# Start-up of the first layer: order in which the x blocks are turned and split, and in which the lower bounds are computed

A Trainium2 kernel in Tile, reviewed for correctness before it was run.

## The reference

~~~python
import math
import jax, jax.numpy as jnp
from jax import lax
import numpy as np
D_MODEL = 1024
BATCH = 1
SEQ = 1024
DEPTH = 2
N_A_LAYERS = DEPTH // 2
N_B_LAYERS = DEPTH - N_A_LAYERS
HG_HEADS = 8
HG_DIM = D_MODEL // HG_HEADS
HG_CHUNK = 32
SW_Q_HEADS = 16
SW_KV_HEADS = 4
SW_HEAD_DIM = D_MODEL // SW_Q_HEADS
SW_GROUP = SW_Q_HEADS // SW_KV_HEADS
SW_WINDOW = 128
REL_BUCKETS = 32
REL_MAX_DIST = 128
FFN_DIM = 2816
CONV_WIDTH = 3
ALPHA = (2.0 * DEPTH) ** 0.25
BETA = (8.0 * DEPTH) ** -0.25
LN_EPS = 1e-5
RMS_EPS = 1e-6
kernel_name = "yoco_hgrn2_swa_sink_convffn"
def layer_norm(x, g, b):
    xf = x.astype(jnp.float32)
    mu = xf.mean(-1, keepdims=True)
    var = jnp.square(xf - mu).mean(-1, keepdims=True)
    y = (xf - mu) * lax.rsqrt(var + LN_EPS) * g.astype(jnp.float32) + b.astype(jnp.float32)
    return y.astype(x.dtype)
def hgrn2_chunkwise(q, k, v, log_f):
    B, S, H, Dk = q.shape
    Dv = v.shape[-1]
    n = S // HG_CHUNK
    def chunks(a):
        return a.reshape(B, n, HG_CHUNK, H, a.shape[-1]).transpose(1, 0, 3, 2, 4)
    qc, kc, vc = chunks(q), chunks(k), chunks(v)
    bc = jnp.cumsum(chunks(log_f), axis=3)
    causal = jnp.tril(jnp.ones((HG_CHUNK, HG_CHUNK), dtype=bool))[:, :, None]
    def step(state, inp):
        q_, k_, v_, b_ = inp
        o_inter = jnp.einsum('bhtk,bhkv->bhtv', q_ * jnp.exp(b_), state)
        diff = b_[:, :, :, None, :] - b_[:, :, None, :, :]
        decay = jnp.where(causal, jnp.exp(jnp.minimum(diff, 0.0)), 0.0)
        scores = jnp.einsum('bhtsk,bhsk->bhts', q_[:, :, :, None, :] * decay, k_)
        o = o_inter + jnp.einsum('bhts,bhsv->bhtv', scores, v_)
        b_last = b_[:, :, -1, :]
        k_dec = k_ * jnp.exp(b_last[:, :, None, :] - b_)
        state = jnp.exp(b_last)[..., None] * state + jnp.einsum('bhsk,bhsv->bhkv', k_dec, v_)
        return state, o
    state0 = jnp.zeros((B, H, Dk, Dv), jnp.float32)
    _, o = lax.scan(step, state0, (qc, kc, vc, bc))
    return o.transpose(1, 0, 3, 2, 4).reshape(B, S, H, Dv)
def hgrn2_mixer(h, w_in, lower_bound, g_norm_w, w_out):
    B, S, D = h.shape
    q, f, i, g = jnp.split(h @ w_in, 4, axis=-1)
    def heads(a):
        return a.reshape(B, S, HG_HEADS, HG_DIM).astype(jnp.float32)
    lb = lower_bound.astype(jnp.float32).reshape(HG_HEADS, HG_DIM)
    fg = lb + (1.0 - lb) * jax.nn.sigmoid(heads(f))
    o = hgrn2_chunkwise(jax.nn.silu(heads(q)), 1.0 - fg, heads(i), jnp.log(fg))
    o = o * lax.rsqrt(jnp.mean(jnp.square(o), -1, keepdims=True) + RMS_EPS)
    o = o * g_norm_w.astype(jnp.float32) * jax.nn.silu(heads(g))
    return o.reshape(B, S, D).astype(h.dtype) @ w_out
def t5_causal_bucket(dist):
    exact = REL_BUCKETS // 2
    d = jnp.maximum(dist, 1).astype(jnp.float32)
    log_b = exact + (jnp.log(d / exact) / math.log(REL_MAX_DIST / exact)
                     * (REL_BUCKETS - exact)).astype(jnp.int32)
    return jnp.where(dist < exact, dist, jnp.minimum(log_b, REL_BUCKETS - 1))
def banded_bias_and_mask(rel_table, n_blocks):
    t = jnp.arange(SW_WINDOW)[:, None] + SW_WINDOW
    s = jnp.arange(2 * SW_WINDOW)[None, :]
    dist = t - s
    bias = rel_table[t5_causal_bucket(jnp.maximum(dist, 0))].transpose(2, 0, 1)
    band = (dist >= 0) & (dist < SW_WINDOW)
    has_prev = (jnp.arange(n_blocks) > 0)[:, None, None]
    mask = band[None] & (has_prev | (s >= SW_WINDOW)[None])
    return bias, mask
def swa_sink_mixer(h, k, v, w_q, sinks, bias, mask, w_out):
    B, S, D = h.shape
    nb = S // SW_WINDOW
    q = (h @ w_q).reshape(B, nb, SW_WINDOW, SW_KV_HEADS, SW_GROUP, SW_HEAD_DIM)
    def with_prev(a):
        ab = a.reshape(B, nb, SW_WINDOW, SW_KV_HEADS, SW_HEAD_DIM)
        prev = jnp.pad(ab, ((0, 0), (1, 0), (0, 0), (0, 0), (0, 0)))[:, :-1]
        return jnp.concatenate([prev, ab], axis=2)
    kk, vv = with_prev(k), with_prev(v)
    scale = SW_HEAD_DIM ** -0.5
    logits = jnp.einsum('bntgrd,bnsgd->bngrts', q, kk).astype(jnp.float32) * scale
    logits = logits + bias.astype(jnp.float32).reshape(SW_KV_HEADS, SW_GROUP, SW_WINDOW, 2 * SW_WINDOW)
    logits = jnp.where(mask[None, :, None, None], logits, -jnp.inf)
    sink = sinks.astype(jnp.float32).reshape(1, 1, SW_KV_HEADS, SW_GROUP, 1)
    m = jnp.maximum(logits.max(-1), sink)
    p = jnp.exp(logits - m[..., None])
    denom = p.sum(-1) + jnp.exp(sink - m)
    o = jnp.einsum('bngrts,bnsgd->bntgrd', p, vv.astype(jnp.float32))
    o = o / jnp.moveaxis(denom, -1, 2)[..., None]
    return o.reshape(B, S, D).astype(h.dtype) @ w_out
def conv_ffn(h, w_in, conv_w, conv_b, w_out):
    u = h @ w_in
    C = u.shape[-1]
    u = lax.conv_general_dilated(u, conv_w[:, None, :], window_strides=(1,),
                                 padding=[(CONV_WIDTH - 1, 0)],
                                 dimension_numbers=('NWC', 'WIO', 'NWC'),
                                 feature_group_count=C) + conv_b
    a, b = jnp.split(u, 2, axis=-1)
    return (jax.nn.silu(a) * b) @ w_out
def setup_inputs(seed: int = 0) -> dict:
    key = jax.random.key(seed)
    ks = jax.random.split(key, 24)
    D, F = D_MODEL, FFN_DIM
    kv_dim = SW_KV_HEADS * SW_HEAD_DIM
    nrm = jax.random.normal
    x = nrm(ks[0], (BATCH, SEQ, D), jnp.float32)
    hgrn_w_in = nrm(ks[1], (N_A_LAYERS, D, 4 * D), jnp.float32) * D ** -0.5
    hgrn_w_in = hgrn_w_in.at[..., 2 * D:3 * D].multiply(BETA)
    hgrn_lb_logits = nrm(ks[2], (N_A_LAYERS + 1, D), jnp.float32) * 0.5
    hgrn_gnorm_w = 1.0 + 0.02 * nrm(ks[3], (N_A_LAYERS, HG_DIM), jnp.float32)
    hgrn_w_out = nrm(ks[4], (N_A_LAYERS, D, D), jnp.float32) * D ** -0.5 * BETA
    swa_w_q = nrm(ks[5], (N_B_LAYERS, D, D), jnp.float32) * D ** -0.5
    swa_sinks = nrm(ks[6], (N_B_LAYERS, SW_Q_HEADS), jnp.float32) * 0.5
    swa_w_out = nrm(ks[7], (N_B_LAYERS, D, D), jnp.float32) * D ** -0.5 * BETA
    shared_w_kv = nrm(ks[8], (D, 2 * kv_dim), jnp.float32) * D ** -0.5
    shared_w_kv = shared_w_kv.at[:, kv_dim:].multiply(BETA)
    rel_bias = nrm(ks[9], (REL_BUCKETS, SW_Q_HEADS), jnp.float32) * 0.5
    ffn_w_in = nrm(ks[10], (DEPTH, D, 2 * F), jnp.float32) * D ** -0.5 * BETA
    ffn_conv_w = nrm(ks[11], (DEPTH, CONV_WIDTH, 2 * F), jnp.float32) * CONV_WIDTH ** -0.5
    ffn_conv_b = nrm(ks[12], (DEPTH, 2 * F), jnp.float32) * 0.02
    ffn_w_out = nrm(ks[13], (DEPTH, F, D), jnp.float32) * F ** -0.5 * BETA
    ln_mix_g = 1.0 + 0.02 * nrm(ks[14], (DEPTH, D), jnp.float32)
    ln_mix_b = 0.02 * nrm(ks[15], (DEPTH, D), jnp.float32)
    ln_ffn_g = 1.0 + 0.02 * nrm(ks[16], (DEPTH, D), jnp.float32)
    ln_ffn_b = 0.02 * nrm(ks[17], (DEPTH, D), jnp.float32)
    return {"x": x, "hgrn_w_in": hgrn_w_in, "hgrn_lb_logits": hgrn_lb_logits,
            "hgrn_gnorm_w": hgrn_gnorm_w, "hgrn_w_out": hgrn_w_out,
            "swa_w_q": swa_w_q, "swa_sinks": swa_sinks, "swa_w_out": swa_w_out,
            "shared_w_kv": shared_w_kv, "rel_bias": rel_bias,
            "ffn_w_in": ffn_w_in, "ffn_conv_w": ffn_conv_w, "ffn_conv_b": ffn_conv_b,
            "ffn_w_out": ffn_w_out, "ln_mix_g": ln_mix_g, "ln_mix_b": ln_mix_b,
            "ln_ffn_g": ln_ffn_g, "ln_ffn_b": ln_ffn_b}
def reference(x, hgrn_w_in, hgrn_lb_logits, hgrn_gnorm_w, hgrn_w_out,
              swa_w_q, swa_sinks, swa_w_out, shared_w_kv, rel_bias,
              ffn_w_in, ffn_conv_w, ffn_conv_b, ffn_w_out,
              ln_mix_g, ln_mix_b, ln_ffn_g, ln_ffn_b):
    B, S, D = x.shape
    n_blocks = S // SW_WINDOW
    lower_bounds = jnp.cumsum(jax.nn.softmax(hgrn_lb_logits.astype(jnp.float32), axis=0), axis=0)
    bias, mask = banded_bias_and_mask(rel_bias, n_blocks)
    h = x
    k_shared = v_shared = None
    for layer in range(DEPTH):
        if layer < N_A_LAYERS:
            mix = hgrn2_mixer(h, hgrn_w_in[layer], lower_bounds[layer],
                              hgrn_gnorm_w[layer], hgrn_w_out[layer])
        else:
            j = layer - N_A_LAYERS
            mix = swa_sink_mixer(h, k_shared, v_shared, swa_w_q[j], swa_sinks[j],
                                 bias, mask, swa_w_out[j])
        h = layer_norm(ALPHA * h + mix, ln_mix_g[layer], ln_mix_b[layer])
        ff = conv_ffn(h, ffn_w_in[layer], ffn_conv_w[layer], ffn_conv_b[layer], ffn_w_out[layer])
        h = layer_norm(ALPHA * h + ff, ln_ffn_g[layer], ln_ffn_b[layer])
        if layer == N_A_LAYERS - 1:
            k_flat, v_flat = jnp.split(h @ shared_w_kv, 2, axis=-1)
            k_shared = k_flat.reshape(B, S, SW_KV_HEADS, SW_HEAD_DIM)
            v_shared = v_flat.reshape(B, S, SW_KV_HEADS, SW_HEAD_DIM)
    return h
_drawn_inputs = setup_inputs
def setup_inputs(seed=0):
    import zlib
    import numpy as np
    out = dict(_drawn_inputs(seed))
    spreads = {}
    factors = {'hgrn_lb_logits': 4.483,
     'hgrn_gnorm_w': 25.717,
     'swa_sinks': 37.944,
     'rel_bias': 4.733,
     'ffn_conv_b': 8.0}
    for name, (base, spread) in spreads.items():
        noise = np.random.default_rng([zlib.crc32(name.encode()), seed]).standard_normal(out[name].shape)
        drawn = base * np.exp(spread * noise) if base else spread * noise
        out[name] = __import__('jax').numpy.asarray(drawn.astype(out[name].dtype))
    for name, factor in factors.items():
        out[name] = (out[name] * factor).astype(out[name].dtype)
    return out
~~~

## The kernel before

This version passed the check below.

Parts that the change does not touch are left out, as marked.

~~~python
from contextlib import ExitStack, nullcontext
import numpy as np
import concourse.bass as bass
import concourse.tile as tile
from concourse import mybir
from concourse._compat import with_exitstack
from concourse.masks import make_identity
F32 = mybir.dt.float32
F32R = mybir.dt.float32r
U8 = mybir.dt.uint8
AF = mybir.ActivationFunctionType
ALU = mybir.AluOpType
P = 128
S = 1024
D = 1024
NB = S // P
KC = D // P
BL = 32
NH = 8
FF = 2816
NF = FF // P
ALPHA = float(4.0 ** 0.25)
LN_EPS = 1e-5
RMS_EPS = 1e-6
FAR = 3.0e38
BUCKETS = (list(range(16)) + [16] * 3 + [17] * 2 + [18] * 3 + [19] * 3 + [20] * 4 + [21] * 4
# ... lines 27 to 45 left out
class Order:
# ... lines 47 to 53 left out
    def behind(self, us, least):
        return max(self.v - self.t + us, least)
    def spawn(self, gen, delay=0.0):
        task = [self.t + delay, gen]
        self.chains.append(task)
# ... lines 59 to 66 left out
    def later(self, delay, make):
        def one():
            make()
            yield 0.0
        return self.spawn(one(), delay)
    def tick(self):
        for task in sorted(self.chains, key=lambda k: k[0]):
            if task[0] <= self.t:
                self.step(task)
        while self.fill and self.v < self.t + 1.5 and self.fill():
            pass
    def finish(self, tasks):
        for task in tasks:
            while task[1] is not None:
                self.step(task)
@with_exitstack
def trunk(ctx: ExitStack, tc: tile.TileContext, a: dict, out: bass.AP):
    nc = tc.nc
    PS = bass.MemoryType.PSUM
    od = Order()
    EN = mybir.EngineType
    cp = ctx.enter_context(tc.tile_pool(name="cp", bufs=1))
    sm = ctx.enter_context(tc.tile_pool(name="sm", bufs=2))
    sp = ctx.enter_context(tc.tile_pool(name="sp", bufs=1))
    mmp = ctx.enter_context(tc.tile_pool(name="mmp", bufs=4, space=PS))
    axp = ctx.enter_context(tc.tile_pool(name="axp", bufs=2, space=PS))
    drp = ctx.enter_context(tc.tile_pool(name="drp", bufs=1, space=bass.MemoryType.DRAM))
    ident = cp.tile([P, P], F32, name="ident")
    nhalf = cp.tile([P, 1], F32, name="nhalf")
    par = cp.tile([P, 17], F32, name="par")
    cwt = cp.tile([P, 2, 4, 2 * NF], F32, name="cwt")
    lbt = cp.tile([P, 2, NH], F32, name="lbt")
    msk = cp.tile([P, 7 * BL + P], U8, name="msk")
    edge = cp.tile([P, 120], F32, name="edge")
    T = cp.tile([P, 2, KC, S], F32R, name="T")
    Y = cp.tile([P, 8, D], F32, name="Y")
    HL = cp.tile([P, 12, 1024], F32R, name="HL")
    rim = sp.tile([P, 32], F32, name="rim")
    h2d = drp.tile([P, 8, D], F32, name="h2d")
    ynd = drp.tile([P, 8, D], F32, name="ynd")
    gd = drp.tile([P, NF, S], F32, name="gd")
    rbd = drp.tile([16, 2 * P], F32, name="rbd")
    gd1 = drp.tile([2, D], F32, name="gd1")
    nc.gpsimd.dma_start(gd1, a["ln_mix_g"])
    bsd = [drp.tile([P, FF // 256, 2, D], F32, name=f"bsd{l}") for l in range(2)]
    def psmm():
        return mmp.tile([P, 512], F32, name="psmm")
    def psax():
        return axp.tile([P, 1024], F32, name="psax")
# ... lines 116 to 119 left out
    def raw_tail(pool):
        tail["raw"] = [pool.tile([P, 1024], F32, name=f"raw{i}") for i in range(3)]
# ... lines 122 to 177 left out
    def ln_half(tb, i):
        if tb not in half_stats:
            half_stats[tb] = sm.tile([P, 2, 6], F32, name="st", bufs=8)
        nc.vector.bn_stats(half_stats[tb][:, i, :], Y[:, tb, i * 512:(i + 1) * 512])
    def ln_stats(tb):
        st = half_stats.pop(tb)
        mv = sm.tile([P, 2], F32, name="mv")
        rs = sm.tile([P, 1], F32, name="rs")
        nc.vector.bn_aggr(mv, st)
        nc.vector.tensor_scalar(rs, mv[:, 1:2], 1.0, LN_EPS, op0=ALU.mult, op1=ALU.add)
        nc.gpsimd.tensor_tensor(rs, rs, nhalf, op=ALU.pow)
        return mv, rs
    def ln_affine(tb, rows, dst, n=1):
# ... lines 191 to 196 left out
        for hs in parts:
            nc.vector.scalar_tensor_tensor(y[:, hs], y[:, hs], rs, rows[1][:, hs], op0=ALU.mult, op1=ALU.add)
            nc.sync.dma_start(dst(hs), y[:, hs])
    def turn_block(tb):
        ps = psax()
        for kc in range(KC):
# ... lines 203 to 217 left out
    def ln_mid(tb, down):
        if tb == 3:
            yield 11.0
            turn_block(tb)
            return
        quarters(Y[:, tb, :], h2d[:, tb, :])
# ... lines 224 to 252 left out
    def out_proj(us, begun, rows, resid, ff, ln):
# ... lines 254 to 258 left out
        for dh in range(2):
# ... lines 260 to 262 left out
            for tb in range(NB):
# ... lines 264 to 278 left out
                if dh == 1:
                    tasks.append(od.spawn(ln(tb)))
                    od.tick()
        return tasks
# ... lines 283 to 287 left out
    class Up:
        def __init__(self, l, pool, rx):
            self.l, self.rx = l, rx
            self.wv = a["ffn_w_in"][l].rearrange("(kc p) c -> p kc c", p=P)
            self.TX = pool.tile([P, 3, 2, 4, 512], F32R, name="TX")
# ... lines 293 to 361 left out
        def product(self, p, fc, ps):
            TX = self.TX
# ... lines 364 to 408 left out
        def run(self, ready, down):
            od.finish(ready[:4])
            tiles = [psax(), psax()]
            ax = [tiles[i % 2][:, i // 2 * 512:(i // 2 + 1) * 512] for i in range(4)]
            for (p, fc), ps in zip([(p, fc) for p in (4, 5) for fc in range(2)], ax):
                self.product(p, fc, ps)
            od.finish(ready[4:])
            mm = [psmm() for _ in range(4)]
            self.pairs = [mm, ax]
# ... lines 418 to 429 left out
            for fc in range(2, NF):
                if fc > 2:
                    self.weights(fc)
                for p in (1, 2, 6, 7, 4, 5, 3):
                    self.collect(p, fc, self.product(p, fc, banks[n % 8]))
                    n += 1
                    if fc == NF - 1 and p in (1, 6, 4):
                        down.ahead.append(down.operands(0, len(down.ahead)))
    class Down:
        H = NF // 2
        ORDER = [1, 2, 5, 6, 7, 3, 4]
        def __init__(self, l, raw):
            self.last = l == 1
            self.w, self.sums, self.tasks, self.ahead = a["ffn_w_out"][l], bsd[l], [], []
            self.raw = list(raw)
        def begin(self, pool, banks):
            self.banks = banks
            self.R = pool.tile([P, 2, self.H, 512], F32, name="R")
            n = len(self.ahead) % 3
            self.raw = self.raw[:3 - n] + [pool.tile([P, 1024], F32, name="rd")] + self.raw[3 - n:]
        def block_a(self, dst, k, ar, ac):
# ... lines 451 to 457 left out
        def operands(self, i, k):
            p = self.ORDER[i]
            R = self.R[:, :, k, :] if i > 1 else None
# ... lines 461 to 502 left out
        def evacuate(self, p, tb, ps, ln):
# ... lines 504 to 514 left out
            if p in (3, 4):
                task = ln(tb if p == 3 else tb + 4, self)
                if task is not None:
                    self.tasks.append(od.spawn(task))
        def product(self, i, ln):
            p, H = self.ORDER[i], self.H
            banks = self.banks[i % 2]
            hls, late = dict(enumerate(self.ahead)) if i == 0 else {}, H - (4 if p == 4 or self.last and p == 3 else 5)
            if self.last and p == 4:
                late = 0
            held = []
            steps = [(k, tb) for k in range(late) for tb in range(4)]
            for k, tb in steps + [(k, tb) for tb in range(4) for k in range(late, H)]:
                if k not in hls:
                    hls[k] = self.operands(i, k)
                hl = hls[k]
                mm3(banks[tb], lambda j: hl[:, j, 0, tb * P:(tb + 1) * P], lambda j: hl[:, j, 1, :],
                    k == 0, k == H - 1)
                od.tick()
                if k == H - 1:
                    if i < 2:
                        self.later.append(lambda p=p, tb=tb: self.evacuate(p, tb, banks[tb], ln))
                    elif p == 6 or self.last and p == 3:
                        held.append(tb)
                        if tb > 1:
                            self.evacuate(p, held.pop(0), banks[tb - 2], ln)
                    else:
                        self.evacuate(p, tb, banks[tb], ln)
                yield
            for tb in held:
                self.evacuate(p, tb, banks[tb], ln)
        def run(self, end_rows, ln):
            self.later = []
            residual = dict(zip(range(2, 40, 5), (0, 4, 1, 5, 2, 6, 3, 7)))
            for i in range(7):
                for n, _ in enumerate(self.product(i, ln)):
                    tb = residual.get(44 * i + n)
                    if tb is not None:
                        nc.sync.dma_start(Y[:, tb, :], ynd[:, tb, :])
                    if n % 4 == 3 and (i == 0 and n > 36 or i == 1 and n < 20 or i > 1) and self.later:
                        self.later.pop(0)()
                    if i == 5 and n == 20 and end_rows is not None:
                        row_tiles([self.free_rows(j) for j in range(2)], *end_rows)
            return self.tasks
        def free_rows(self, j):
            return self.R[:, 0, 2 * j:2 * j + 2, :].rearrange("p a n -> p (a n)")
        def free_turned(self, tb):
            return self.R[:, 1, 2 * tb:2 * tb + 2, :].rearrange("p a n -> p (a n)")
    x = a["x"][0]
    w_in = a["hgrn_w_in"][0]
    w_iv = w_in.rearrange("(p kc) c -> p kc c", p=P)
    hgrn_pool = tc.tile_pool(name="hp", bufs=1, reuse_waits="tile")
    with tc.tile_pool(name="t", bufs=1, reuse_waits="tile") as raws, hgrn_pool as hp:
        raw_tail(raws)
        def ig_load(h, u):
            return load(lambda r: [(r.rearrange("p (k g c) -> p k g c", k=4, g=2)[:, :, g, :],
                                    w_iv[:, 4 * u:4 * u + 4, (2 + g) * D + h * P:(2 + g) * D + (h + 1) * P])
                                   for g in range(2)])
        def ig_split(raw, eng=None):
            return split_raw(raw, eng).rearrange("p h (k c) -> p h k c", k=4)
        def qf_load(h, g):
            c0 = g * D + h * P
            return load(lambda r: [(r.rearrange("p (k c) -> p k c", k=KC), w_iv[:, :, c0:c0 + P])])
        def qf_split(raw, eng=None):
            return split_raw(raw, eng).rearrange("p h (k c) -> p h k c", k=KC)
        VG = {-1: hp.tile([P, NB, 2, P], F32, name="VG", bufs=2)}
        values_in, soon, gated = [-1], [], {}
        def values(h, tb, ps):
            vg = VG[h][:, tb]
            nc.scalar.copy(vg, ps[:, 256:].rearrange("p (g c) -> p g c", g=2))
            yield 0.9
            nc.vector.tensor_tensor(vg, vg, ps[:, :256].rearrange("p (g c) -> p g c", g=2), op=ALU.add)
            od.vec(0.45)
            if tb == NB - 1:
                values_in[0] = h
            if tb % 2:
                G = VG[h][:, tb - 1:tb + 1, 1, :]
                sg = hp.tile([P, 2, P], F32, name="sg")
                yield 0.7
                nc.scalar.activation(sg, G, AF.Sigmoid)
                yield 0.8
                nc.vector.tensor_tensor(G, G, sg, op=ALU.mult)
                od.vec(0.4)
        def first_values(ps):
            pv = ps.rearrange("p (t g c) -> p t g c", t=2, g=2)
            vg = VG[0][:, :2]
            nc.scalar.activation(vg[:, :, 1, :], pv[:, :, 1, :], AF.Sigmoid)
            nc.scalar.copy(vg[:, :, 0, :], pv[:, :, 0, :])
            yield 1.4
            nc.vector.tensor_tensor(vg[:, :, 1, :], vg[:, :, 1, :], pv[:, :, 1, :], op=ALU.mult)
            od.vec(0.4)
        def ig_block(h, us, tp, ahead=None):
            if tp == 0:
                VG[h] = hp.tile([P, NB, 2, P], F32, name="VG", bufs=2)
            if ahead:
                ps = psmm()
                first_rows(us, ps, ahead)
                soon.append(od.spawn(first_values(ps)))
                gated[h] = soon[-1:]
            for tb in () if ahead else (2 * tp, 2 * tp + 1):
                ps, ts = psmm(), slice(tb * P, (tb + 1) * P)
                for kc in range(KC):
                    w = us[kc // 4]
                    nc.tensor.matmul(ps, T[:, 0, kc, ts], w[:, :, kc % 4, :], start=kc == 0, stop=False)
                    nc.tensor.matmul(ps[:, :256], T[:, 1, kc, ts], w[:, 0, kc % 4, :], start=False, stop=kc == KC - 1)
                    od.t += 0.347
                    od.tick()
                soon.append(od.spawn(values(h, tb, ps)))
                gated.setdefault(h, []).append(soon[-1])
                od.tick()
        def soon_all(left=0):
            while len(soon) > left:
                od.finish([soon.pop(0)])
        def ig_first(raw):
            hl = hl_at(ring["hl"] % 6)
            ring["hl"] += 1
            by_gate = lambda t: t.rearrange("p (k g c) -> p k g c", k=4, g=2)
            for g in range(2):
                nc.vector.tensor_copy(by_gate(hl[:, 0])[:, :, g, :], by_gate(raw)[:, :, g, :])
            low_part(hl[:, 1], raw, hl[:, 0], nc.gpsimd)
            return hl.rearrange("p h (k c) -> p h k c", k=4)
        def ig_second(raw):
            hl = hl_at(ring["hl"] % 6)
            ring["hl"] += 1
            for k in range(2):
                nc.scalar.copy(hl[:, 0, 512 * k:512 * (k + 1)], raw[:, 512 * k:512 * (k + 1)])
            low_part(hl[:, 1], raw, hl[:, 0], None)
            return hl.rearrange("p h (k c) -> p h k c", k=4)
        def first_rows(us, ps, ahead):
            for i in range(2):
                passes = [(0, 0, 0), (1, 0, 0), (0, 0, 1), (1, 0, 1), (0, 1, 0), (0, 1, 1)] if i == 0 else [
                    (0, 0, 0), (0, 0, 1), (0, 1, 0), (0, 1, 1), (1, 0, 0), (1, 0, 1)]
                for n, (x, w, u) in enumerate(passes):
                    for k in range(4):
                        nc.tensor.matmul(ps[:, i * 256:(i + 1) * 256], T[:, x, 4 * u + k, i * P:(i + 1) * P], us[u][:, w, k, :],
                                         start=n + k == 0, stop=n == 5 and k == 3)
                        od.t += 256 / 2365.0
                    if i == 0 and n == 3 or i == 1 and n in (1, 3):
                        next(ahead, None)
                    od.tick()
        still = Y[:, 7, :P]
        nc.vector.memset(still, 0.0)
        make_identity(nc, ident)
        nc.gpsimd.memset(nhalf, -0.5)
        one = hp.tile([P, P], F32, name="one")
        nc.gpsimd.memset(one, 1.0)
        A = hp.tile([P, NB, P], F32, name="A")
        nc.gpsimd.memset(A, 0.0)
        Ab = hp.tile([P, NB, BL], F32, name="Ab")
        nc.gpsimd.memset(Ab, 0.0)
        with tc.tile_pool(name="ep", bufs=1, reuse_waits="tile") as ep:
            pr = ep.tile([17, P], F32, name="pr")
            def x_load(tb):
                nc.sync.dma_start(Y[:, tb, :], x[tb * P:(tb + 1) * P, :])
            def x_quarters(tb, n):
                quarters(Y[:, tb:tb + n, :].rearrange("p n d -> p (n d)"), x[tb * P:(tb + n) * P, :])
            def x_turn(tb):
                turn_squares(Y[:, tb, :], Y[:, tb - 3, :])
            def x_split(tb):
                split_turned(tb, Y[:, tb - 3, :])
            def x_block(tb):
                ts = slice(tb * P, (tb + 1) * P)
                halves = [psmm() for _ in range(2)]
                for k in range(KC):
                    tr(halves[k // 4][:, k % 4 * P:(k % 4 + 1) * P], Y[:, tb, k::KC])
                for i, ps in enumerate(halves):
                    ks = slice(4 * i, 4 * i + 4)
                    split(T[:, 0, ks, ts], T[:, 1, ks, ts], ps.rearrange("p (k t) -> p k t", k=4))
            def x_pair(tb):
                for t in (tb, tb + 1):
                    yield 0.0
                    x_turn(t)
                    x_split(t)
                    yield 2.0
            warm = sm.tile([P, 1], F32, name="warm")
            mf = hp.tile([P, 7 * BL + P], F32, name="kd")
            nc.gpsimd.dma_start(pr[:16, :], a["hgrn_lb_logits"].rearrange("r (k p) -> (r k) p", p=P))
            nc.gpsimd.dma_start(pr[16:17, :], a["hgrn_gnorm_w"])
            with tc.manual_schedule(engines={EN.PE, EN.SP, EN.Activation, EN.DVE}):
                nc.scalar.activation(warm, nhalf, AF.Exp)
                x_load(0)
                raw0 = ig_load(0, 0)
                raw1 = ig_load(0, 1)
                for tb in range(1, 3):
                    x_load(tb)
                x_quarters(3, 1)
                us = [ig_first(raw0)]
                lm = ep.tile([P, NH], F32, name="lm")
                le = ep.tile([P, 2, NH], F32, name="le")
                idle = psmm()
                for n in (9, 3):
                    for _ in range(n):
                        nc.tensor.matmul(idle[:, :P], still, still, start=True, stop=True)
                    if n == 9:
                        x_block(0)
                us.append(ig_second(raw1))
                def x_first():
                    x_block(1)
                    yield 1.0
                    x_turn(3)
                    turn_block(2)
                    yield 1.2
                    x_split(3)
                def lower_bounds():
                    yield 0.0
                    ps = psmm()
                    nc.tensor.transpose(ps[:, :17], pr, ident[:17, :17])
                    nc.vector.tensor_copy(par, ps[:, :17])
                    nc.vector.tensor_tensor(lm, par[:, 0:8], par[:, 8:16], op=ALU.max)
                    for r in range(2):
                        nc.vector.tensor_tensor(le[:, r, :], par[:, 8 * r:8 * r + 8], lm, op=ALU.subtract)
                    nc.scalar.activation(le, le, AF.Exp)
                    nc.scalar.activation(warm, nhalf, AF.Sigmoid)
                    nc.vector.tensor_tensor(lm, le[:, 0, :], le[:, 1, :], op=ALU.add)
                    nc.vector.reciprocal(lm, lm)
                    nc.vector.tensor_tensor(lbt[:, 0, :], le[:, 0, :], lm, op=ALU.mult)
                    nc.vector.tensor_scalar(lbt[:, 1, :], lbt[:, 0, :], -1.0, 1.0, op0=ALU.mult, op1=ALU.add)
                bounds = od.spawn(lower_bounds(), 4.9)
                ahead = x_first()
                ig_block(0, us, 0, ahead=ahead)
                od.finish([od.spawn(ahead), bounds])
                x_quarters(4, 2)
                raws0 = {"f": qf_load(0, 1)}
                x_quarters(6, 2)
                raws0["q"] = qf_load(0, 0)
                nc.sync.dma_start(mf, a["masks"])
                w0 = {}
                for tp in range(1, NB // 2 - 1):
                    ahead = od.spawn(x_pair(2 * tp + 2), 0.5)
                    ig_block(0, us, tp)
                    od.finish([ahead])
                    soon_all(1)
                w0["f"] = qf_split(raws0["f"])
                ig_block(0, us, NB // 2 - 1)
                w0["q"] = qf_split(raws0["q"])
                soon_all()
                nc.vector.tensor_copy(msk, mf)
        def conv_params():
            yield 330.0
            for l in range(2):
                crs = []
                for k in range(2):
                    crs.append(hp.tile([88, P], F32, name="cr", bufs=2))
                    for j in range(2):
                        q = 2 * k + j
                        src = a["ffn_conv_w"][l, q] if q < 3 else a["ffn_conv_b"][l]
                        nc.scalar.dma_start(crs[k][44 * j:44 * (j + 1), :], src.rearrange("(c p) -> c p", p=P))
                yield 10.0
                for k, cr in enumerate(crs):
                    ps = psmm()
                    nc.tensor.transpose(ps[:, :88], cr, ident[:88, :88])
                    nc.vector.tensor_copy(cwt[:, l, 2 * k:2 * k + 2, :],
                                          ps[:, :88].rearrange("p (a b) -> p a b", a=2))
                    yield 3.0
            rb = hp.tile([32, 16], F32, name="rb")
            nc.scalar.dma_start(rb, a["rel_bias"])
            oh = hp.tile([32, 2 * P], F32, name="oh")
            nc.scalar.dma_start(oh, a["onehot"])
            yield 10.0
            ps = psmm()
            nc.tensor.matmul(ps[:16, :2 * P], rb, oh, start=True, stop=True)
            rl = hp.tile([16, 2 * P], F32, name="rl")
            nc.vector.tensor_scalar(rl, ps[:16, :2 * P], -1.0, None, op0=ALU.mult)
            yield 3.0
            nc.scalar.dma_start(rbd, rl)
        params = od.spawn(conv_params())
        def qf(h, weights):
            qs = hp.tile([P, S], F32, name="qs")
            fg = hp.tile([P, S], F32, name="fg")
            kp = hp.tile([P, S], F32, name="kp", bufs=2)
            for half in range(2):
                ts = slice(half * 512, (half + 1) * 512)
                ps = psmm()
                proj_T(weights["f"], half, ps)
                nc.scalar.activation(fg[:, ts], ps, AF.Sigmoid)
                nc.scalar.activation(fg[:, ts], fg[:, ts], AF.Identity, bias=lbt[:, 0, h:h + 1],
                                     scale=lbt[:, 1, h:h + 1])
                nc.scalar.activation(kp[:, ts], fg[:, ts], AF.Identity, bias=one[:, 0:1], scale=-1.0)
                yield
                ps = psmm()
                proj_T(weights["q"], half, ps)
                nc.scalar.activation(qs[:, ts], ps, AF.Sigmoid)
                def query(ts=ts, ps=ps):
                    nc.vector.tensor_tensor(qs[:, ts], qs[:, ts], ps, op=ALU.mult)
                    od.vec(0.7)
                if half == 0:
                    soon.append(od.later(1.2, query))
                else:
                    query()
                yield
            weights["out"] = qs, fg, kp
        def recur(h, qs, fg, kp):
            qp = hp.tile([P, S], F32, name="qp")
            tot = hp.tile([P, S], F32, name="tot")
            def column_sums(ps, r, n):
                rv = r.rearrange("p (c b t) -> p c b t", b=P // BL, t=n)
                for b in range(P // BL):
                    mm32(ps[b * BL:(b + 1) * BL], one[:, :BL], rv[:, :, b, :], cost=ps.shape[1] / 2400.0,
                         tile_position=(0, b * BL))
            def place(dst, mi, src, view=lambda t: t):
                mask = view(msk[:, mi * BL:(mi + 1) * BL])
                nc.vector.copy_predicated(dst, mask.unsqueeze(1).to_broadcast(list(dst.shape)), src)
                od.vec(0.4)
            def second(v, m):
                return v.rearrange("p c (b u m) -> p c b u m", u=2, m=m)[:, :, :, 1, :]
            def scores(i, pv, K, Q):
                m = 1 << i
                qv = Q.rearrange("p (c s) -> p c s", s=BL)
                pv = pv.rearrange("p c (b m) -> p c b m", m=m)
                for c in range(NB):
                    for b in range(P // BL):
                        o, g = b * BL, c * (P // BL) + b
                        mm32(pv[o:o + BL, c], K[:, g * BL:(g + 1) * BL], second(qv, m)[:, g], cost=0.03,
                             tile_position=(0, o))
                def put():
                    mask = msk[:, (2 + i) * BL:(3 + i) * BL].rearrange("p (b u m) -> p b u m", u=2, m=m)[:, :, 1, :]
                    dst = second(Ab, m)
                    nc.vector.copy_predicated(dst, mask.unsqueeze(1).to_broadcast(list(dst.shape)), pv)
                    od.vec(0.3)
                return put
            def blocks(i, pv, K, Q):
                m = 1 << i
                for c in range(NB):
                    for b in range(P // (2 * m)):
                        t = 2 * m * b + m
                        for o in range(2 * m * b, 2 * m * b + m, BL):
                            mm32(pv[o:o + BL, c, t:t + m], K[:, c * P + o:c * P + o + BL],
                                 Q[:, c * P + t:c * P + t + m], cost=0.03 * m / BL, tile_position=(0, o))
                def put():
                    for b in range(P // (2 * m)):
                        o = 2 * m * b
                        nc.scalar.copy(A[o:o + m, :, o + m:o + 2 * m], pv[o:o + m, :, o + m:o + 2 * m])
                return put
            def stash(i, t):
                halves = lambda v: v.rearrange("p (b u m) -> p b u m", u=2, m=1 << i)
                nc.scalar.copy(halves(t)[:, :, 1, :], halves(qp)[:, :, 1, :])
                nc.scalar.copy(halves(t)[:, :, 0, :], halves(kp)[:, :, 0, :])
                return t
            level = [fg, 0]
            def update(i):
                m = 1 << i
                nb = S // (2 * m)
                Tm, off = level
                qv = qp.rearrange("p (b u m) -> p b u m", u=2, m=m)
                kv = kp.rearrange("p (b u m) -> p b u m", u=2, m=m)
                tv = Tm[:, off:off + 2 * nb].rearrange("p (b u) -> p b u", u=2)
                nc.vector.tensor_tensor(qv[:, :, 1, :], qv[:, :, 1, :],
                                        tv[:, :, 0:1].to_broadcast([P, nb, m]), op=ALU.mult)
                nc.vector.tensor_tensor(kv[:, :, 0, :], kv[:, :, 0, :],
                                        tv[:, :, 1:2].to_broadcast([P, nb, m]), op=ALU.mult)
                noff = 0 if i == 0 else off + 2 * nb
                nc.vector.tensor_tensor(tot[:, noff:noff + nb], tv[:, :, 0], tv[:, :, 1], op=ALU.mult)
                level[:] = tot, noff
                od.vec(1.3 + nb / 700.0)
            yield 0.0
            r0 = hp.tile([P, S], F32, name="St")
            nc.vector.tensor_tensor(r0, qs, kp, op=ALU.mult)
            nc.vector.tensor_tensor(qp, qs, fg, op=ALU.mult)
            od.vec(4.4)
            idle = VG[h - 1].rearrange("p c g d -> p (c g d)")
            r1 = idle[:, S:S + S // 2]
            nc.vector.tensor_tensor(r1, kp[:, 0::2], qp[:, 1::2], op=ALU.mult)
            update(0)
            r2 = hp.tile([P, 2, S // 4, 2], F32, name="kd")
            for j in range(2):
                nc.vector.tensor_tensor(r2[:, j], kp[:, j::4].unsqueeze(2).to_broadcast([P, S // 4, 2]),
                                        qp.rearrange("p (b u) -> p b u", u=4)[:, :, 2:], op=ALU.mult)
            yield od.behind(-1.0, 5.0)
            update(1)
            early = stash(2, idle[:, :S])
            yield od.behind(0.0, 0.5)
            update(2)
            yield od.behind(0.6, 2.1)
            ps = psax()
            chunks = lambda t: t.rearrange("p (c t) -> p c t", c=NB)
            sums0, sums1, sums2 = ps[:, :256], ps[:, 256:384], ps[:, 512:768]
            column_sums(sums0, r0, 32)
            column_sums(sums1, r1, 16)
            column_sums(sums2, r2.rearrange("p j b u -> p (j b u)"), 16)
            puts = [scores(2, chunks(ps[:, 384:512]), early, early), scores(3, chunks(ps[:, 768:896]), kp, qp)]
            update(3)
            early = stash(4, hp.tile([P, S], F32, name="kd"))
# ... lines 897 to 910 left out
            early = stash(6, hp.tile([P, S], F32, name="kd"))
# ... lines 912 to 926 left out
            kd = hp.tile([P, S], F32, name="kd")
# ... lines 928 to 931 left out
            V, G = VG[h][:, :, 0, :], VG[h][:, :, 1, :]
# ... lines 933 to 936 left out
            St = hp.tile([P, NB, P], F32, name="St")
# ... lines 938 to 947 left out
            for c in range(NB):
                cs = slice(c * P, (c + 1) * P)
                mm32(ps[:, cs], A[:, c, :], V[:, c, :], stop=c == 0)
                if c:
                    mm32(ps[:, cs], qp[:, cs], St[:, c, :], start=False)
            od.finish(gated[h])
            og = hp.tile([P, NB, P], F32, name="og")
            pv = ps.rearrange("p (c t) -> p c t", c=NB)
            nc.vector.tensor_tensor(og, pv, G, op=ALU.mult)
            od.vec(1.2)
            values_done[0] = h
            normed.append(od.spawn(norm(h, pv, og)))
        def norm(h, pv, og):
            ss = sm.tile([P, NB], F32, name="ss")
            junk = hp.tile([P, P], F32, name="sq")
# ... lines 963 to 966 left out
            nc.gpsimd.tensor_scalar(ss, ss, 1.0 / P, RMS_EPS, op0=ALU.mult, op1=ALU.add)
            nc.gpsimd.tensor_tensor(ss, ss, nhalf.to_broadcast([P, NB]), op=ALU.pow)
            yield 5.4
            nc.vector.tensor_tensor(og, og, ss.unsqueeze(2).to_broadcast([P, NB, P]), op=ALU.mult)
# ... lines 971 to 1012 left out
        def rest():
            while lowparts:
                lay_low()
            od.finish(old)
            soon[:] = [t for t in soon if t[1] is not None]
            old[:] = soon
# ... lines 1019 to 1055 left out
        with tc.manual_schedule(engines={EN.PE, EN.SP, EN.Activation, EN.DVE, EN.Pool}):
# ... lines 1057 to 1068 left out
            def all_heads():
                h = -1
                while h < NH - 1:
# ... lines 1072 to 1074 left out
                    yield from recur(h, *args)
            task = od.spawn(all_heads())
            w = nw
            for h in range(1, NH):
# ... lines 1079 to 1096 left out
                for tp in range(NB // 2):
# ... lines 1098 to 1100 left out
                    if h == NH - 1 and tp:
                        moved.append(od.spawn(moves(tp - 1), 0.8))
                        if tp == 1:
                            rest()
# ... lines 1105 to 1114 left out
            soon_all()
            od.finish([params] + moved[:2])
            moved.append(od.spawn(moves(NB // 2 - 1), 3.0))
            us = out_us
            begun = []
# ... lines 1120 to 1135 left out
            while values_done[0] < NH - 1:
                od.step(task)
            od.finish(moved)
            while movelows:
                lay_moved()
            od.fill = None
            ps = psax()
            for tb in range(4, 6):
                begun.append(ps[:, (tb - 4) * 512:(tb - 3) * 512])
                out_part(begun[tb], us, tb, range(KC - 1))
            od.finish(normed)
    def ffn(l, begun, us, rows, resid, end_rows, ln):
        with tc.tile_pool(name=f"t{l}", bufs=1, reuse_waits="tile") as pool:
            tail["R"] = pool.tile([P, 3, 1024], F32R, name="HT")
            tail["raw"] = [pool.tile([P, 1024], F32, name=f"rx{i}") for i in range(3)]
            down = Down(l, tail["raw"])
            with tc.tile_pool(name=f"u{l}", bufs=1, reuse_waits="tile") as pu:
# ... lines 1153 to 1155 left out
            with tc.tile_pool(name=f"d{l}", bufs=1, reuse_waits="tile") as pd:
# ... lines 1157 to 1163 left out
    with (tc.tile_pool(name="ta", bufs=1, reuse_waits="tile") as raws,
          tc.tile_pool(name="at", bufs=1, reuse_waits="tile") as at):
        raw_tail(raws)
        Kh = at.tile([P, 2, 2, S], F32R, name="Kh")
        tri = at.tile([P, 2, P], F32, name="tri")
        nc.scalar.dma_start(tri, a["tri"])
        sinks = at.tile([P, P], F32, name="sk")
# ... lines 1171 to 1174 left out
        Kl = at.tile([P, 2, S], F32R, name="Kl")
        Vt = at.tile([P, NB, 256], F32, name="Vt")
# ... lines 1177 to 1203 left out
        W0 = at.tile([P, 2, 4, P], F32, name="W0")
        bfs = {}
        def bias_load(c):
            pp, r = divmod(c, 4)
            bfs[c] = at.tile([P, 2, P], F32, name="bf", bufs=3)
# ... lines 1209 to 1218 left out
        def q_proj(hl):
            qs, done = [], []
            yield qs, done
            for half in range(2):
                q = at.tile([P, 2, 512], F32R, name="q", bufs=3)
# ... lines 1224 to 1241 left out
        class Step:
# ... lines 1243 to 1257 left out
            def take(self):
                Xs = at.tile([P, 2, 2, P + 32], F32, name="X", bufs=4)
# ... lines 1260 to 1274 left out
            def exps(self):
                nm = sm.tile([P, 2, 2], F32, name="nm")
                self.dn = sm.tile([P, 2, 2], F32, name="dn")
                nc.vector.tensor_reduce(nm, self.Xs, axis=mybir.AxisListType.X, op=ALU.min)
                for e in range(2):
                    for jj in range(2):
                        nc.scalar.activation(self.Xs[:, e, jj, :], self.Xs[:, e, jj, :], AF.Exp, bias=nm[:, e, jj:jj + 1],
                                             scale=-1.0, accum_out=self.dn[:, e, jj:jj + 1])
            def shares(self):
# ... lines 1284 to 1327 left out
        with tc.manual_schedule(engines={EN.PE, EN.Activation, EN.DVE, EN.Pool}):
            od.finish(lns[:4])
            k_part(0)
            hl = q_unit(0)
# ... lines 1332 to 1336 left out
            for _ in range(4):
                next(g)
            od.finish(lns[4:6])
            v_part(2)
            while done:
                q_split(*done.pop(0))
            od.finish(lns[6:])
            k_part(1)
            hl = q_unit(1)
# ... lines 1346 to 1350 left out
            nc.scalar.activation(sm.tile([P, 1], F32, name="warm"), nhalf, AF.Exp)
# ... lines 1352 to 1431 left out
_INS = ["x", "hgrn_w_in", "hgrn_lb_logits", "hgrn_gnorm_w", "hgrn_w_out", "swa_w_q", "swa_sinks", "swa_w_out",
        "shared_w_kv", "rel_bias", "ffn_w_in", "ffn_conv_w", "ffn_conv_b", "ffn_w_out",
        "ln_mix_g", "ln_mix_b", "ln_ffn_g", "ln_ffn_b"]
def build(arrays):
    import concourse.bacc as bacc
    nc = bacc.Bacc("TRN2", target_bir_lowering=False, num_devices=1, dynamic_dma_scratch_size=1024)
    aps = {n: nc.dram_tensor(f"in_{n}_dram", v.shape, mybir.dt.from_np(v.dtype), kind="ExternalInput").ap()
           for n, v in arrays.items()}
    out = nc.dram_tensor("out_0_dram", (1, S, D), F32, kind="ExternalOutput").ap()
# ... lines 1441 to 1451 left out
~~~

## The change

The prologue is re-staggered so that each x block is turned one step before it is split, and the vector work of one block fills the wait of the next. `x_first` now carries the whole early sequence: block 1, the turn of block 3, the lower-bound logits, block 2, the split of block 3, the turn of block 4 and the final lower-bound arithmetic. The separately spawned lower-bound task is replaced by `lower_logits` and `lower_bounds` at fixed places in that sequence. `x_pair` then only splits a block that is already turned and turns its successor.

~~~diff
--- before.py
+++ after.py
@@ -681,11 +681,11 @@
                     ks = slice(4 * i, 4 * i + 4)
                     split(T[:, 0, ks, ts], T[:, 1, ks, ts], ps.rearrange("p (k t) -> p k t", k=4))
             def x_pair(tb):
                 for t in (tb, tb + 1):
-                    yield 0.0
-                    x_turn(t)
                     x_split(t)
+                    if t < NB - 1:
+                        x_turn(t + 1)
                     yield 2.0
             warm = sm.tile([P, 1], F32, name="warm")
             mf = hp.tile([P, 7 * BL + P], F32, name="kd")
             nc.gpsimd.dma_start(pr[:16, :], a["hgrn_lb_logits"].rearrange("r (k p) -> (r k) p", p=P))
@@ -707,33 +707,35 @@
                         nc.tensor.matmul(idle[:, :P], still, still, start=True, stop=True)
                     if n == 9:
                         x_block(0)
                 us.append(ig_second(raw1))
-                def x_first():
-                    x_block(1)
-                    yield 1.0
-                    x_turn(3)
-                    turn_block(2)
-                    yield 1.2
-                    x_split(3)
-                def lower_bounds():
-                    yield 0.0
+                def lower_logits():
                     ps = psmm()
                     nc.tensor.transpose(ps[:, :17], pr, ident[:17, :17])
                     nc.vector.tensor_copy(par, ps[:, :17])
                     nc.vector.tensor_tensor(lm, par[:, 0:8], par[:, 8:16], op=ALU.max)
                     for r in range(2):
                         nc.vector.tensor_tensor(le[:, r, :], par[:, 8 * r:8 * r + 8], lm, op=ALU.subtract)
-                    nc.scalar.activation(le, le, AF.Exp)
-                    nc.scalar.activation(warm, nhalf, AF.Sigmoid)
+                def lower_bounds():
                     nc.vector.tensor_tensor(lm, le[:, 0, :], le[:, 1, :], op=ALU.add)
                     nc.vector.reciprocal(lm, lm)
                     nc.vector.tensor_tensor(lbt[:, 0, :], le[:, 0, :], lm, op=ALU.mult)
                     nc.vector.tensor_scalar(lbt[:, 1, :], lbt[:, 0, :], -1.0, 1.0, op0=ALU.mult, op1=ALU.add)
-                bounds = od.spawn(lower_bounds(), 4.9)
+                def x_first():
+                    x_block(1)
+                    x_turn(3)
+                    lower_logits()
+                    yield 1.0
+                    turn_block(2)
+                    nc.scalar.activation(le, le, AF.Exp)
+                    x_split(3)
+                    nc.scalar.activation(warm, nhalf, AF.Sigmoid)
+                    yield 1.2
+                    x_turn(4)
+                    lower_bounds()
                 ahead = x_first()
                 ig_block(0, us, 0, ahead=ahead)
-                od.finish([od.spawn(ahead), bounds])
+                od.finish([od.spawn(ahead)])
                 x_quarters(4, 2)
                 raws0 = {"f": qf_load(0, 1)}
                 x_quarters(6, 2)
                 raws0["q"] = qf_load(0, 0)
~~~

## The check

The check is the build for the chip, then a run in the instruction-level simulator with its race detector on. The run must end, and the outputs must be finite and agree with the reference within bounds. The ways it can end:

A. it passes
B. a data race: two accesses to the same memory (SBUF, PSUM or DRAM) that nothing orders, a PSUM bank conflict among them
C. a semaphore race: a wait that different increments can meet, or an increment or clear that is not ordered with a wait and can change what the wait sees
D. deadlock or hang: instructions wait on each other for ever, whether the build finds the cycle, the simulator stops, or the run times out
E. NaN or inf turns up in an output or on the way
F. wrong values: finite, but they differ from the reference by more than the check allows
G. a read of memory that was never written or still holds another tile's data, or an access out of bounds
H. the build refuses the kernel: no space, an operand or instruction that the hardware rules do not allow, or a check of the builder such as low-precision accumulation
I. the chip stops the program with an error

## The review, before the run

The region is under `tc.manual_schedule(engines={EN.PE, EN.SP, EN.Activation, EN.DVE})`. The order in which Python emits instructions is therefore the order each of these engines runs them. Tile derives dependencies from that same order, so a read emitted before its load does not wait for the load.

**When x_first runs.** `first_rows` calls `next(ahead, None)` for `i == 0 and n == 3` and for `i == 1 and n in (1, 3)`, which makes three calls.
- Call 1 emits `x_block(1)`, `x_turn(3)` and `lower_logits()`.
- Call 2 emits `turn_block(2)`, the Exp, `x_split(3)` and the Sigmoid warm-up.
- Call 3 emits `x_turn(4)` and `lower_bounds()`, then the generator ends.
- Any remainder would be forced by `od.finish([od.spawn(ahead)])`.

**Loads against reads of Y (least trust).** Before `ig_block(0, us, 0, ahead=ahead)` the code emits `x_load(0)`, `x_load(1)`, `x_load(2)` and `x_quarters(3, 1)`. Blocks 0 to 3 are therefore loaded.

`x_quarters(4, 2)`, the load of blocks 4 and 5, stands after `od.finish([od.spawn(ahead)])`. Yet `x_turn(4)` is `turn_squares(Y[:, 4, :], Y[:, 1, :])` and has already been emitted by then.

The only other early write outside blocks 0 to 3 is `still = Y[:, 7, :P]` with its memset, which does not touch block 4. `Y` comes from the `cp` pool with `bufs=1` and is a fresh tile, so no earlier contents can stand in.

Tile sees a read of `Y[:, 4, :]` with no earlier writer. It then makes the DMA wait for that read as write-after-read. The turn reads bytes that were never written, which the simulator holds as NaN.

Nothing repairs this later. `x_pair(4)` now starts with `x_split(4)`, which takes the bad turned copy in `Y[:, 1, :]`, and block 4 is not turned again. The old `x_pair` ran `x_turn(4)` after both `x_quarters` calls, so the old order was sound.

**Other turns.** `x_turn(5)`, `x_turn(6)` and `x_turn(7)` come from `x_pair` inside the `tp` loop, after `x_quarters(4, 2)` and `x_quarters(6, 2)`. The guard `t < NB - 1` stops at block 7. Each of blocks 3 to 7 is split once, after its turn.

**Scratch reuse in Y.** The turns of 3, 4, 5, 6 and 7 write blocks 0, 1, 2, 3 and 4. Each of those was consumed earlier in program order, by `x_block(0)`, `x_block(1)`, `turn_block(2)`, `x_turn(3)` and `x_turn(4)`. Tile orders these pairs.

**Lower bounds.** `par`, `lm` and `le` are written in `lower_logits`, the Exp on `le` follows in call 2, and `lower_bounds` follows in call 3. Data order is kept, and `lbt` is ready before `qf` uses it.

**PSUM.** `psmm` has four slots. The sequence is `idle`, two halves of block 0, the `ps` of `first_rows`, two halves of block 1, then the logits. Tiles five to seven take the slots of `idle` and the two block-0 halves, all finished earlier in program order. There is no slot cycle and no bank conflict.

**Semaphores and races.** Tile generates every wait, and the late DMA is ordered behind the early read. The race detector has nothing unordered to report, and a hang is unlikely because no earlier instruction waits on the later load.

**How it shows.** The first event is a read of unwritten SBUF. If the simulator does not name that read, the same fault surfaces as NaN in `T` for tokens 512 to 639. Its first report could therefore fall under E.

Chances: A 2%, B 2%, C 1%, D 2%, E 38%, F 2%, G 51%, H 1%, I 1%.

Forecast: G

## The result

The version read memory that it had not written, or went out of bounds.

~~~text
RuntimeError: Attempt to read data for sbuf tensor Y_82 (id: 13) accessed memory that's uninitialized
~~~

## The repair

A later version passed the same check. Against the failing version:

~~~diff
--- before.py
+++ after.py
@@ -692,18 +692,19 @@
             nc.gpsimd.dma_start(pr[16:17, :], a["hgrn_gnorm_w"])
             with tc.manual_schedule(engines={EN.PE, EN.SP, EN.Activation, EN.DVE}):
                 nc.scalar.activation(warm, nhalf, AF.Exp)
                 x_load(0)
                 raw0 = ig_load(0, 0)
                 raw1 = ig_load(0, 1)
                 for tb in range(1, 3):
                     x_load(tb)
                 x_quarters(3, 1)
+                x_quarters(4, 2)
                 us = [ig_first(raw0)]
                 lm = ep.tile([P, NH], F32, name="lm")
                 le = ep.tile([P, 2, NH], F32, name="le")
                 idle = psmm()
                 for n in (9, 3):
                     for _ in range(n):
                         nc.tensor.matmul(idle[:, :P], still, still, start=True, stop=True)
                     if n == 9:
                         x_block(0)
@@ -729,19 +730,18 @@
                     nc.scalar.activation(le, le, AF.Exp)
                     x_split(3)
                     nc.scalar.activation(warm, nhalf, AF.Sigmoid)
                     yield 1.2
                     x_turn(4)
                     lower_bounds()
                 ahead = x_first()
                 ig_block(0, us, 0, ahead=ahead)
                 od.finish([od.spawn(ahead)])
-                x_quarters(4, 2)
                 raws0 = {"f": qf_load(0, 1)}
                 x_quarters(6, 2)
                 raws0["q"] = qf_load(0, 0)
                 nc.sync.dma_start(mf, a["masks"])
                 w0 = {}
                 for tp in range(1, NB // 2 - 1):
                     ahead = od.spawn(x_pair(2 * tp + 2), 0.5)
                     ig_block(0, us, tp)
                     od.finish([ahead])
~~~

## Which parts matter

Each of these was run through the same check:

- only the part of the repair at lines 701 to 701 (from `us = [ig_first(raw0)]`) of the failing version: passed the check
- only the part of the repair at lines 738 to 738 (from `x_quarters(4, 2)`) of the failing version: read memory that it had not written, or went out of bounds, as before

## Why

The fault is a read emitted ahead of its load. The new `x_first` ends with `x_turn(4)` followed by `lower_bounds()`. `x_turn(4)` is `turn_squares(Y[:, tb, :], Y[:, tb - 3, :])` with `tb` equal to 4, so it takes block 4 of `Y` and turns it into block 1.

`x_first` is driven by `first_rows`, which calls `next(ahead, None)` at `i == 0 and n == 3` and at `i == 1 and n in (1, 3)`. That is three calls.
- The first runs to `yield 1.0`: `x_block(1)`, `x_turn(3)`, `lower_logits()`.
- The second runs to `yield 1.2`: `turn_block(2)`, the Exp, `x_split(3)`, the Sigmoid.
- The third emits `x_turn(4)` and `lower_bounds()` and ends the generator.

So `x_turn(4)` is emitted inside `ig_block(0, us, 0, ahead=ahead)`. Even a leftover piece would be run by `od.finish([od.spawn(ahead)])`.

The loads emitted by then are `x_load(0)`, `x_load(1)`, `x_load(2)` and `x_quarters(3, 1)`, which cover blocks 0 to 3. The memset of `still` touches part of block 7 only. `x_quarters(4, 2)`, the load of blocks 4 and 5, stands after the `od.finish` line.

Dependencies follow the order of emission. A read with no earlier writer has no write to wait for, and a later load of the same bytes is ordered after it. Block 4 is therefore read unwritten, and the simulator stops with `sbuf tensor Y_82 (id: 13) accessed memory that's uninitialized`.

The old code emitted `x_turn(4)` only from `x_pair`, in the `tp` loop after both `x_quarters` calls, and that version passed.

The repair puts `x_quarters(4, 2)` directly after `x_quarters(3, 1)`, ahead of `x_first`. The read in `x_turn(4)` now has a writer to wait for. This cures the fault: the right bytes are present, and the version with this addition alone passed the comparison with the reference.

In that run the old load still stood after `od.finish`, so blocks 4 and 5 were loaded twice. The code shows why this did no harm. The second load brings the same bytes of x, and the only later turn that writes block 4 is `x_turn(7)`, emitted after it.

Deleting the later load is only removal of a duplicate. Run alone it failed as before, as expected: blocks 4 and 5 then have no load in the prologue at all.

The other turns need no change. `x_turn(5)`, `x_turn(6)` and `x_turn(7)` come from `x_pair` in the loop, after both loads. The reordering of the lower bounds has no part in the fault.

The message names the tensor, not the block or the instruction. The bodies of `turn_squares` and `quarters` are left out, so which engine made the read is not settled. Blocks 4 and 5 moved together. The count above says that an early load of block 4 alone would do, with block 5 loaded where it was; not run.

## On a chip

It would do harm: the turn would take whatever bytes block 4 of `Y` held, `x_split(4)` would carry them into `T` for tokens 512 to 639, and the output would be wrong with no wait to catch it. This rests on the code, where the load is emitted after the read and block 4 is not turned again; nothing was run on a chip.

## The review in hindsight

The review named the cause and chose the right letter. The deciding step was to list the loads emitted before `ig_block` and set them against the turns: "`x_quarters(4, 2)`, the load of blocks 4 and 5, stands after `od.finish([od.spawn(ahead)])`. Yet `x_turn(4)` ... has already been emitted by then."

Counting the three `next` calls fixed where that turn lands. The line that `Y` has `bufs=1` in `cp`, with only a memset in block 7, closed the way out that some earlier writer might cover block 4.

The review also saw that the later turns come after their loads and that the data order of the lower bounds holds. The runs of the parts agree: the early load alone is the cure. The weight left on E allowed for the bad read going unnamed; the simulator stopped at the read itself, so no NaN reached `T`.

## What to carry to other kernels

When work is moved earlier in a hand-ordered schedule, list every region of each buffer it reads and find the load or write of that region above the new place in emitted order; here `Y` had loads above, but none of block 4. A dependency tracker that works from emission order cannot make a read wait for a load that comes later in the program. For generators advanced by `next`, count the calls to learn where each piece is emitted, then compare that point with the loads in the surrounding code.
